# A change to a kernel

A Trainium2 kernel in Tile. Each change is traced through the code before it is run; then its result is given, and at the end why.

## The inputs

From the reference program:

~~~python
D_MODEL = 1024
BATCH = 1
SEQ = 2048
DEPTH = 1
DEC_BATCH = 1
DEC_SEQ = 64
PAST_LEN = 512
CHUNK = 64
N_ATT_HEADS = 8
HEAD_DIM = 64
D_ATT = N_ATT_HEADS * HEAD_DIM
D_SSM = D_MODEL - D_ATT
D_MIX = D_ATT + D_SSM
SSM_GROUP = 16
N_SSM_GROUPS = D_SSM // SSM_GROUP
SSM_STATE = 64
D_FF = ((8 * D_MODEL + 3 * 256 - 1) // (3 * 256)) * 256
D_IN = 3 * D_ATT + N_ATT_HEADS + D_SSM
Q_BLOCK = 128
FORGET_BIAS_INIT = 2.0
EPS = 1e-6
kernel_name = "fox_s5_hybrid_stream_step"
~~~

The reference program's inputs, by name, type and shape:

~~~text
x_prompt: float32 [1, 2048, 1024]
x_sample: float32 [1, 64, 1024]
c_prompt: float32 [1, 1024]
c_sample: float32 [1, 1024]
cache_k: float32 [1, 1, 8, 512, 64]
cache_v: float32 [1, 1, 8, 512, 64]
cache_logf: float32 [1, 1, 8, 512]
state_ssm_re: float32 [1, 1, 32, 64]
state_ssm_im: float32 [1, 1, 32, 64]
w_ada: float32 [1, 1024, 6144]
b_ada: float32 [1, 6144]
g_pre_mix: float32 [1, 1024]
g_post_mix: float32 [1, 1024]
g_pre_ffn: float32 [1, 1024]
g_post_ffn: float32 [1, 1024]
w_in: float32 [1, 1024, 2056]
b_forget: float32 [1, 8]
ssm_a_re: float32 [1, 32, 64]
ssm_a_im: float32 [1, 32, 64]
ssm_log_dt: float32 [1, 32]
ssm_b_re: float32 [1, 32, 64, 16]
ssm_b_im: float32 [1, 32, 64, 16]
ssm_c_re: float32 [1, 32, 16, 64]
ssm_c_im: float32 [1, 32, 16, 64]
ssm_d: float32 [1, 512]
w_glu: float32 [1, 512, 512]
w_out: float32 [1, 1024, 1024]
w_gate: float32 [1, 1024, 2816]
w_up: float32 [1, 1024, 2816]
w_down: float32 [1, 2816, 1024]
~~~

## The kernel

This version passes the check below. Parts that the changes do not touch are left out, as marked.

~~~python
import math
from contextlib import ExitStack
import concourse.bass as bass
import concourse.tile as tile
from concourse import mybir
from concourse._compat import with_exitstack
from concourse.masks import make_identity
F32 = mybir.dt.float32
F32R = mybir.dt.float32r
BF = mybir.dt.bfloat16
I32 = mybir.dt.int32
AF = mybir.ActivationFunctionType
OP = mybir.AluOpType
# ... lines 14 to 16 left out
D = 1024
KD = 8
NP = 2048
NS = 64
T = NP + NS
PAST = 512
H = 8
HD = 64
DA = 512
DS = 512
G = 32
P = 64
M = 16
L = 8
FF = 2816
NF = FF // 128
DIN = 2056
EPS = 1e-6
BIG = 3.0e38
# ... lines 36 to 41 stand in the diff
GC = 66
GLU0 = 24
MR = 3
HFB = 3
WV = 12
PB = 3
VF = (0,)
FILL = 1
SIDE = 3
GELU_A = 0.044715
# ... lines 52 to 55 left out
def f32(ap):
    return ap.bitcast(F32)
@with_exitstack
def hybrid_layer(ctx: ExitStack, tc: tile.TileContext, I, O):
    nc = tc.nc
    pe, dve, act, pool, sp = nc.tensor, nc.vector, nc.scalar, nc.gpsimd, nc.sync
    ctx.enter_context(nc.allow_non_contiguous_dma(reason="small strided parameter loads"))
    consts = ctx.enter_context(tc.tile_pool(name="consts", bufs=1))
    dr = ctx.enter_context(tc.tile_pool(name="scratch", bufs=1, space=DRAM))
    def scratch(name, shape):
# ... lines 66 to 72 stand in the diff
    MIX = [scratch(f"MIX{b}", [DA, n]) for b, (_, n) in enumerate(BLK)]
    X1 = scratch("X1", [T, D])
    MIXS = scratch("MIXS", [DS, T])
    HB = [[scratch(f"HB{u}_{i}", [128, 4, n]) for i in range(7)] for u, (_, n) in enumerate(UB)]
    HS = [scratch(f"HS{i}", [NF // 2, 128, UC]) for i in range(7)]
    WDT = [scratch(f"WDT{i}", [NF // 2, 128, 512]) for i in range(4)]
    WST = [scratch(f"WST{m}", [NF // 2, 128, 4, 512]) for m in range(2)]
    HMF = scratch("HMF", [128, KD, T])
    GR = scratch("GR", [2, 2, D])
    ident = consts.tile([128, 128], F32, name="ident")
# ... lines 83 to 96 left out
    def bank(use):
        i = turn.get(use, 0)
        turn[use] = i + 1
        b = plan[use][i % len(plan[use])]
        return psum.tile([128, 512], F32, name=f"bank{b}")
# ... lines 102 to 104 left out
    def split(hi, lo, x, hi_eng=pool, lo_eng=dve):
        hi_eng.tensor_scalar(hi, x, 1.0, 0.0, op0=OP.mult, op1=OP.add)
        lo_eng.tensor_sub(lo, x, f32(hi))
    def wraw(src, a, b):
        raw = raws[-1].tile([128, a, b], F32, name="raw", tag="raw", bufs=raw_bufs[-1])
        sp.dma_start(raw, src)
        return raw
    def wtile(src, a, b, lo_eng=dve):
        ring = rings[-1]
        raw = wraw(src, a, b)
# ... lines 115 to 130 left out
    sk = p1.enter_context(tc.tile_pool(name="s5k", bufs=1, reuse_waits="tile"))
# ... lines 132 to 161 left out
    def ada_vec(v, gname=None, exact=False, halves=(0, 1)):
        ada = adap[0]
        for half in halves:
            c0 = v * D + half * 512
            pm = None
            for jj in range(4):
                src = w_ada[:, 2 * jj:2 * jj + 2, c0:c0 + 512]
# ... lines 169 to 200 left out
            if v not in (2, 5):
                dst = (gs if v in (1, 4) else sh)[v // 3]
# ... lines 203 to 207 left out
    def s5_powers(sk, sa):
        n_ = [0]
        def sm(shape, dt=F32):
            n_[0] += 1
            return sa.tile(shape, dt, name=f"sm{n_[0]}")
        lr, li, ldt = sm([G, P]), sm([G, P]), sm([G, 1])
        sp.dma_start(lr, I["ssm_a_re"])
        sp.dma_start(li, I["ssm_a_im"])
        sp.dma_start(ldt, I["ssm_log_dt"].rearrange("o g -> g o"))
        def expm1(x, shape, plus=0.0):
            k = sm(shape)
            dve.tensor_scalar(k, x, 1.0 / LN2, 12582912.0, op0=OP.mult, op1=OP.add)
            dve.tensor_scalar(k, k, 12582912.0, None, op0=OP.subtract)
            dve.tensor_scalar(k, k, -126.0, 127.0, op0=OP.max, op1=OP.min)
            r = sm(shape)
            c1 = 0.693359375
            dve.scalar_tensor_tensor(r, k, -c1, x, op0=OP.mult, op1=OP.add)
            dve.scalar_tensor_tensor(r, k, c1 - LN2, r, op0=OP.mult, op1=OP.add)
            q = sm(shape)
            dve.tensor_scalar(q, r, 1.0 / math.factorial(9), None, op0=OP.mult)
            for n in range(8, 0, -1):
                dve.scalar_tensor_tensor(q, q, 1.0 / math.factorial(n), r, op0=OP.add, op1=OP.mult)
            ki = sm(shape, I32)
            dve.tensor_scalar(ki, k, 127.0, 8388608.0, op0=OP.add, op1=OP.mult)
            p2 = ki.bitcast(F32)
            dve.tensor_mul(q, q, p2)
            dve.scalar_tensor_tensor(q, p2, plus - 1.0, q, op0=OP.add, op1=OP.add)
            return q
        dt = expm1(ldt, [G, 1], 1.0)
        xr, th = sm([G, P]), sm([G, P])
        dve.tensor_scalar(xr, lr, dt, None, op0=OP.mult)
        dve.tensor_scalar(th, li, dt, None, op0=OP.mult)
        em1 = expm1(xr, [G, P])
        er = sm([G, P])
        dve.tensor_scalar(er, em1, 1.0, None, op0=OP.add)
        k = sm([G, P])
        dve.tensor_scalar(k, th, 1.0 / (2 * math.pi), 12582912.0, op0=OP.mult, op1=OP.add)
        dve.tensor_scalar(k, k, 12582912.0, None, op0=OP.subtract)
        c1, c2 = 6.28125, 2029.0 / 1048576.0
        y = sm([G, P])
        dve.scalar_tensor_tensor(y, k, -c1, th, op0=OP.mult, op1=OP.add)
        dve.scalar_tensor_tensor(y, k, -c2, y, op0=OP.mult, op1=OP.add)
        dve.scalar_tensor_tensor(y, k, -(2 * math.pi - c1 - c2), y, op0=OP.mult, op1=OP.add)
        dve.tensor_scalar(y, y, 3.1415925, -3.1415925, op0=OP.min, op1=OP.max)
        sn, s2 = sm([G, P]), sm([G, P])
        act.activation(sn, y, AF.Sin)
# ... lines 254 to 261 stand in the diff
        dve.tensor_add(nr, nr, em1)
        dve.tensor_add(nr, nr, cm1)
        dve.tensor_scalar(ar, nr, 1.0, None, op0=OP.add)
        den, t1 = sm([G, P]), sm([G, P])
        dve.tensor_mul(den, lr, lr)
        dve.tensor_mul(t1, li, li)
        dve.tensor_add(den, den, t1)
        dve.reciprocal(den, den)
        t2 = sm([G, P])
        dve.tensor_mul(t1, nr, lr)
        dve.tensor_mul(t2, ai, li)
        dve.tensor_add(t1, t1, t2)
        dve.tensor_mul(wr, t1, den)
        dve.tensor_mul(t1, ai, lr)
# ... lines 276 to 284 stand in the diff
        dve.memset(pi_[:, 0], 0.0)
# ... lines 286 to 295 stand in the diff
            dve.tensor_mul(u2[:, :n], a_im, b_im)
            dve.tensor_sub(ore, u1[:, :n], u2[:, :n])
            dve.tensor_mul(u1[:, :n], a_re, b_im)
            dve.tensor_mul(u2[:, :n], a_im, b_re)
            dve.tensor_add(oim, u1[:, :n], u2[:, :n])
        for n in (1, 2, 4):
            bre = pr[:, n:n + 1].to_broadcast([128, n, G])
# ... lines 303 to 321 stand in the diff
        for t, nm in ((br, "ssm_b_re"), (bi, "ssm_b_im")):
            for gh in range(2):
                sp.dma_start(t[gh * 64:gh * 64 + 64], I[nm].rearrange("(k a) p m -> a p k m", a=2)[gh])
        bb, cc = (sk.tile([128, 2, G // 2, M], F32, name=nm) for nm in ("bb", "cc"))
        tt = sa.tile(big, F32, name="tt")
        wr, wi = (ww[:, i, :, None].to_broadcast(big) for i in range(2))
        pool.tensor_mul(bb[:, 0], wr, br)
        pool.tensor_mul(tt, wi, bi)
        pool.tensor_sub(bb[:, 0], bb[:, 0], tt)
        pool.tensor_mul(bb[:, 1], wr, bi)
        pool.tensor_mul(tt, wi, br)
        pool.tensor_add(bb[:, 1], bb[:, 1], tt)
        for q in range(4):
            cl = sa.tile([128, 2, P], F32, name="cl")
            sp.dma_start(cl[:, 0], I["ssm_c_re"].rearrange("g m p -> (g m) p")[q * 128:(q + 1) * 128])
            sp.dma_start(cl[:, 1], I["ssm_c_im"].rearrange("g m p -> (g m) p")[q * 128:(q + 1) * 128])
            pt = bank("tp")[:, :128]
            tr(pt, cl.rearrange("c a p -> c (a p)"))
            pv = pt.rearrange("p (k a m) -> p a k m", a=2, m=M)
            for gh in range(2):
                for ri in range(2):
                    dve.tensor_copy(cc[gh * 64:gh * 64 + 64, ri, 4 * q:4 * q + 4], pv[ri * 64:ri * 64 + 64, gh])
# ... lines 344 to 379 stand in the diff
    ones8 = res1.tile([H, 512], F32, name="ones8")
    f_prev = [None]
    fill = []
    s5gen = [None]
    def filler(n=1):
        for _ in range(n):
            while fill:
                g = fill.pop(0)
                try:
                    next(g)
# ... lines 390 to 393 left out
    def tiles_of(b):
        t0, n = BLK[b]
        return list(range(t0 // 128, t0 // 128 + (n + 127) // 128))
    def col_tile(hi, lo, hm, m, chunks):
        hmh, hml = hm
        accs = [bank("mm")[:m, :cn] for _, cn in chunks]
        terms = [(hi, hmh), (hi, hml), (lo, hmh)] if lo is not None else [(hi, hmh), (hi, hml)]
        for k in range(KD):
            for q, (w, x) in enumerate(terms):
                for acc, (c0, cn) in zip(accs, chunks):
                    pe.matmul(acc, w[:, k, :], x[k][:, c0:c0 + cn], start=k == 0 and q == 0,
                              stop=k == KD - 1 and q == len(terms) - 1)
        return accs
    def p1a():
        wk = p1a_.enter_context(tc.tile_pool(name="wk1a", bufs=2, reuse_waits="tile"))
        wup = p1a_.enter_context(tc.tile_pool(name="wu", bufs=1, reuse_waits="tile"))
        sa = p1a_.enter_context(tc.tile_pool(name="s5a", bufs=1, reuse_waits="tile"))
        xs = {}
        def x_prep(b):
            for t in tiles_of(b):
                src, r = tok_rows(I["x_prompt"], I["x_sample"], t)
                xt = wk.tile([128, D], F32, name="xt")
                sp.dma_start(xt[:r], src)
                xs[t] = wk.tile([128, D], F32, name="xs", bufs=5)
# ... lines 418 to 422 left out
        def log_sigmoid(x, shape):
            def tmp(nm):
                return wk.tile([128, 5, H], F32, name=nm, bufs=1)[:shape[0], :shape[1]]
# ... lines 426 to 440 left out
        def forget(b, gall):
            t0, n = BLK[b]
# ... lines 443 to 468 left out
        def past_decay():
            prev = None
            for c0 in (256, 0):
                cl = wk.tile([H, 288], F32, name="pcl", bufs=1)
                sp.dma_start(cl[:, 1:257], I["cache_logf"][:, c0:c0 + 256])
                suf = wk.tile([H, 288], F32, name="fs", bufs=2)
# ... lines 475 to 478 left out
                dve.tensor_tensor_scan(suf[:, 255::-1], ones8[:, :256], cl[:, 256:0:-1], suf[:, 256:257],
                                       op0=OP.mult, op1=OP.add)
                prev = suf
                neg = wk.tile([H, 288], F32, name="png", bufs=1)
                dve.tensor_scalar(neg[:, :256], suf[:, 1:257], -1.0, None, op0=OP.mult)
                sp.dma_start(FS[:, c0:c0 + 256], neg[:, :256])
# ... lines 485 to 489 left out
        def hm_prep(b, hm):
            t0, n = BLK[b]
            tiles = tiles_of(b)
            for j in range(KD):
                hm[0].append(hm_tile(b, j, True))
                hm[1].append(hm_tile(b, j, False))
                hf = wk.tile([128, 576], F32, name="hf")
                pt = bank("mm")
# ... lines 498 to 500 left out
                if n > 512:
                    pt = bank("mm")
                    tr(pt[:, :64], xs[16][:64, j * 128:(j + 1) * 128])
                    act.activation(hf[:, 512:576], pt[:, :64], AF.Identity, scale=gs[0][:, j, 1:2],
                                   bias=sh[0][:, j, 1:2])
                split(hm[0][j][:, :n], hm[1][j][:, :n], hf[:, :n])
                if b < NB - 1:
                    sp.dma_start(HMF[:, j, t0:t0 + n], hf[:, :n])
                yield
        for half in range(2):
            for v, gname in ((0, None), (1, "g_pre_mix")):
                for _ in ada_vec(v, gname, True, (half,)):
                    pass
# ... lines 514 to 522 stand in the diff
        split(wg[:, :, 0:H], wg[:, :, 32:32 + H], wgr)
        sp.dma_start(bfg, I["b_forget"].rearrange("o h -> h o"))
        pool.memset(ones8, 1.0)
        wu = []
        for ui in range(4):
            c = 3 * DA + H + ui * 128
            raw = wraw(w_in[:, :, c:c + 128], KD, 128)
            hi = wup.tile([128, KD, 128], F32R, name=f"wuh{ui}")
            lo = wup.tile([128, KD, 128], F32R, name=f"wul{ui}")
            act.activation(hi, raw, AF.Copy)
# ... lines 533 to 536 left out
        for b in range(NB):
            t0, n = BLK[b]
            tiles = tiles_of(b)
            chunks = chunks_of(n)
            for _ in prep_:
# ... lines 542 to 544 left out
            if b + 1 < NB:
                for _ in x_prep(b + 1):
                    pass
                prep_ = hm_prep(b + 1, nxt)
            accs = col_tile(wg, None, hm, 64, chunks)
            gall = wk.tile([H, 576], F32, name="gx", bufs=1)
            for acc, (c0, cn) in zip(accs, chunks):
                gl = wk.tile([H, 576], F32, name="gl", bufs=1)[:, :cn]
                act.activation(gl, acc[32:32 + H], AF.Copy)
                dve.scalar_tensor_tensor(gall[:, c0:c0 + cn], acc[0:H], bfg, gl, op0=OP.add, op1=OP.add)
            fgen = forget(b, gall)
            for ui in range(4):
# ... lines 557 to 568 stand in the diff
                past_decay()
            if b + 1 < NB:
                hm = nxt
# ... lines 572 to 579 stand in the diff
        def outer(k2, n, pw_, v, sign):
            shp = [128, 2, n, M]
            o = s5.tile([128, 2, 2, L + 1, M], F32, name="oc", bufs=1)[:, :, :, :n]
            t = s5.tile([128, 2, 2, L + 1, M], F32, name="ot", bufs=1)[:, :, :, :n]
            pr, pi_ = (pw_[:, i, :, :, None].to_broadcast(shp) for i in range(2))
            vr, vi = (v[:, i, k2, None, :].to_broadcast(shp) for i in range(2))
            dve.tensor_mul(o[:, 0], pr, vr)
            dve.tensor_mul(t[:, 0], pi_, vi)
            dve.tensor_mul(o[:, 1], pr, vi)
            dve.tensor_mul(t[:, 1], pi_, vr)
            dve.tensor_sub(o[:, 0], o[:, 0], t[:, 0])
            if sign > 0:
                dve.tensor_add(o[:, 1], o[:, 1], t[:, 1])
            else:
                dve.scalar_tensor_tensor(o[:, 1], o[:, 1], -1.0, t[:, 1], op0=OP.mult, op1=OP.subtract)
            return o
        def asplit(hi, lo, v):
            act.activation(hi, v, AF.Copy)
            dve.tensor_sub(lo, v, f32(hi))
        pair = {}
        def front(u, st):
# ... lines 601 to 607 stand in the diff
            ur = pair["ur"][:, 4 * (u % 2):4 * (u % 2) + 4]
            ba = outer(k2, L, pw[:, :, k2, L - 1::-1], bb, 1)
            pt = bank("s5p")
            for ri in range(2):
                for gp in range(2):
                    n = 2 * ri + gp
                    tr(pt[:, n * 128:(n + 1) * 128], ba[:, ri, gp].rearrange("p s m -> p (s m)"))
            bh = s5.tile([128, 4, 128], F32R, name="bh")
            bl = s5.tile([128, 4, 128], F32R, name="bl")
# ... lines 617 to 635 stand in the diff
            cl = s5.tile([128, 2, 2, 128], F32R, name="cl", bufs=2)
            for ri in range(2):
                asplit(ch[:, ri], cl[:, ri], ca[:, ri, :, 1:, :].rearrange("p g t m -> p g (t m)"))
            tz = s5.tile([128, 2, 4, 128], F32R, name="tz", bufs=2)
            khl = s5.tile([M, 2, 4, 256], F32R, name="khl")
            pool.memset(f32(khl[:, :, :, 0:128]), 0.0)
            kk = s5.tile([M, 4, 128], F32, name="kk")
            for gh in range(2):
                r = slice(gh * 64, gh * 64 + 64)
                pool.tensor_copy(bz[r, :, :, gh * 32:gh * 32 + M], bb[r, :, k2, :])
            pk = bank("s5p")[:64, :256].rearrange("p (g n) -> p g n", g=2)
            for gp in range(2):
                for ri in range(2):
                    pe.matmul(pk[:, gp], bz[:, ri, gp, :],
                              ca[:, ri, gp, 0:L, :].rearrange("p t m -> p (t m)"), start=ri == 0, stop=ri == 1)
            for gh in range(2):
                act.activation(kk[:, gh::2], pk[gh * 32:gh * 32 + M], AF.Copy)
            for g in range(4):
                dve.scalar_tensor_tensor(kk[:, g, 0:M], ident[:M, :M], dcol[:, g0 + g:g0 + g + 1], kk[:, g, 0:M],
                                         op0=OP.mult, op1=OP.add)
            asplit(khl[:, 0, :, 128:], khl[:, 1, :, 128:], kk)
# ... lines 657 to 662 stand in the diff
            g0, k0 = 4 * u, 2 * u
# ... lines 664 to 711 stand in the diff
            zt = pair["zt"]
# ... lines 713 to 719 stand in the diff
                for ri in range(2):
# ... lines 721 to 731 stand in the diff
                                 zt[s * M:(s + 1) * M])
            yield
        st = {}
        yield from front(0, st)
# ... lines 736 to 744 stand in the diff
        for i in range(4):
            tr(pt[:G // 2, i * 128:(i + 1) * 128], fin[:, i // 2, i % 2])
        act.activation(fo.rearrange("k a p -> k (a p)"), pt[:G // 2], AF.Copy)
        for i, nm in enumerate(("re_prompt", "im_prompt", "re_sample", "im_sample")):
            sp.dma_start(O["new_ssm_" + nm].rearrange("(k a) p -> k (a p)", a=2), fo[:, i])
    def qkv(wk, b, hm):
        t0, n = BLK[b]
        tiles = tiles_of(b)
        chunks = chunks_of(n)
        if hm is None:
            hm = ([], [])
            for j in range(KD):
                hf = wk.tile([128, 576], F32, name="hf", tag="kr")
                sp.dma_start(hf[:, :n], HMF[:, j, t0:t0 + n])
                hm[0].append(hmp.tile([128, 576], F32R, name="hmh"))
                hm[1].append(hmp.tile([128, 576], F32R, name="hml"))
                act.activation(hm[0][j][:, :n], hf[:, :n], AF.Copy)
                dve.tensor_sub(hm[1][j][:, :n], hf[:, :n], f32(hm[0][j][:, :n]))
        def v_out(t, acc):
            r = 128 if t < 16 else 64
            vr = wk.tile([128, H, HD], F32, name="vr", bufs=1)
            act.activation(vr[:r].rearrange("p h d -> p (h d)"), acc, AF.Copy)
            vs = wk.tile([128, H, 2, HD], F32R, name="vs", bufs=1)
            act.activation(vs[:r, :, 0, :], acc.rearrange("p (h d) -> p h d", h=H), AF.Copy)
# ... lines 769 to 774 left out
        def qk_tiles():
            for ctile in (0, 4, 1, 5, 2, 6, 3, 7):
# ... lines 777 to 780 left out
                hl = wk.tile([128, 2, 576], F32R, name="hl")
                kr = wk.tile([128, 576], F32, name="kr", tag="kr") if is_k else None
                sc = 1.0 if is_k else -0.125
                for acc, (c0, cn) in zip(accs, chunks):
                    s = slice(c0, c0 + cn)
# ... lines 786 to 789 left out
                dst = (KHL if is_k else QHL)[ctile % 4]
# ... lines 791 to 807 left out
        def v_tiles():
            filler(FILL + (b < 3))
            accs = {t: bank("mm") for t in tiles}
            for kk in range(4):
                hi, lo = wtile(w_in[:, 2 * kk:2 * kk + 2, 2 * DA:3 * DA], 2, 512)
                for kj in range(2):
                    k = 2 * kk + kj
                    for t in tiles:
                        q = t * 128 - t0
                        r = 128 if t < 16 else 64
                        xh, xl = hm[0][k][:, q:q + r], hm[1][k][:, q:q + r]
# ... lines 819 to 830 left out
    hm3, pw, vecs, scan = p1a()
    p1a_.close()
    with ExitStack() as p1b:
        wkb = p1b.enter_context(tc.tile_pool(name="wk1b", bufs=2, reuse_waits="tile"))
        s5 = p1b.enter_context(tc.tile_pool(name="s5u", bufs=1, reuse_waits="tile"))
# ... lines 836 to 875 left out
    def glu():
# ... lines 877 to 882 left out
        for b in range(nb):
# ... lines 884 to 894 left out
            for o in range(4):
# ... lines 896 to 902 left out
                for hf in range(2):
                    ps = bank("pt")[:, :4 * GC]
# ... lines 905 to 934 left out
    at = p2.enter_context(tc.tile_pool(name="att", bufs=2, reuse_waits="tile"))
# ... lines 936 to 939 left out
    def scores(h, qb, st, rows):
# ... lines 941 to 951 left out
        sp.dma_start(fb, bass.AP(tensor=FP.tensor, offset=FP[h, cs].offset, ap=[[0, 128], [1, 512]]))
# ... lines 953 to 956 left out
        for i in range(4):
# ... lines 958 to 962 left out
            for c0 in range(0, nk, 512):
                cn = min(512, nk - c0)
                ps = bank("qk")
                for s0 in range(0, cn, 512):
                    kb = (c0 + s0) // 512
                    sn = min(512, cn - s0)
# ... lines 969 to 981 left out
            for c0 in range(0, nk, 1024):
                cn = min(1024, nk - c0)
# ... lines 984 to 993 left out
    def values(h, qb, st, rows):
# ... lines 995 to 998 left out
        for kt in range(nkt):
# ... lines 1000 to 1008 left out
            c0 = d * 128
# ... lines 1010 to 1021 left out
            c0 = min(c0, 256)
# ... lines 1023 to 1033 left out
    def sample_head(h):
# ... lines 1035 to 1038 left out
        src = I["cache_k"][h].rearrange("(t p) d -> p t d", p=128)
# ... lines 1040 to 1059 left out
        sp.dma_start(fb, bass.AP(tensor=FS.tensor, offset=FS[h].offset, ap=[[0, 64], [1, NK]]))
        row = fb
        mx = None
        for part, (c0, cn) in enumerate(((0, 288), (288, 288))):
            ps = bank("qk")
# ... lines 1065 to 1084 left out
        pr = at.tile([128, 5, NS], F32, name="spr", bufs=1)
# ... lines 1086 to 1108 left out
        for _ in ys:
            pass
        for _ in xs:
            pass
    def mix_half(mp, t, half, bufs, mr=None, th_=None, tl_=None):
        r = 128 if t < 16 else 64
        b, q = (t // 4, t % 4 * 128) if t < 16 else (3, 512)
        src = MIX[b][:, q:q + r] if half == 0 else MIXS[:, t * 128:t * 128 + r]
# ... lines 1117 to 1122 left out
        if t == 16:
            tl_ = None
            dst = th_[:, :, 64:128]
        else:
            tl_ = tl_ if mp is None else mp.tile([128, 4, 128], F32R, name="ml", bufs=bufs)
            dst = tl_
# ... lines 1129 to 1133 left out
    for _ in range(GLU0):
# ... lines 1135 to 1144 left out
            side.append(wo_half(wop2, 1, lambda: wop2.tile([128, D], F32, name="wr", bufs=2), pool))
# ... lines 1146 to 1151 left out
    m_in = wop2.tile([128, D], F32, name="wr", bufs=2)
    m_hl = wop2.tile([128, 2, 4, 128], F32R, name="wr", bufs=2)
    mix0 = mix_half(None, OT[0], 1, 1, m_in[:, :512].rearrange("p (k t) -> p k t", k=4), m_hl[:, 0], m_hl[:, 1])
    for g in (*side, pend):
        for _ in g:
# ... lines 1157 to 1170 left out
    wk = p3.enter_context(tc.tile_pool(name="wk3", bufs=2, reuse_waits="tile"))
    sml = p3.enter_context(tc.tile_pool(name="sml3", bufs=8, reuse_waits="tile"))
    wop1 = p3.enter_context(tc.tile_pool(name="wout1", bufs=1, reuse_waits="tile"))
# ... lines 1174 to 1179 left out
    def out_half(t, half, parts, accs):
        th_, tl_ = parts
        for k in range(4):
            oh, ol = wo[4 * half + k]
            for dh in range(2):
                ds = slice(dh * 512, (dh + 1) * 512)
                last = half == 0 and k == 3
# ... lines 1187 to 1191 left out
    def out_norm(t, accs):
# ... lines 1193 to 1195 left out
        src, _ = tok_rows(I["x_prompt"], I["x_sample"], t)
        sp.dma_start(xt[:r], src)
        ss2 = sml.tile([128, 2], F32, name="ss2")
        sq = wk.tile([128, D], BF, name="sq", bufs=1)
# ... lines 1200 to 1253 left out
    def prep(u, i, lo_eng, pool_):
# ... lines 1255 to 1257 left out
        bh, bl = (b[:, :, :n] for b in blk[i])
# ... lines 1259 to 1267 left out
    def weight_sums(fp, raws_):
        src, work = [], []
# ... lines 1270 to 1291 left out
    def weight(i, m, fp):
        v = wsp[0].tile([128, 4, 128], F32, name="wv")
        f0 = fp * 256
        if i in (0, 2, 5):
            k0, f = ((0, f0), (4, f0), (4, f0 + 128))[(0, 2, 5).index(i)]
# ... lines 1297 to 1313 left out
    for _ in wo_half(wop1, 0, lambda: wk.tile([128, D], F32, name="xt"), dve):
        pass
    sp.dma_start(g1, bass.AP(tensor=GR.tensor, offset=GR[0, 0].offset, ap=[[0, 128], [1, D]]))
    pre, late = [], None
    parts[OT[0], 0] = mix_half(mp, OT[0], 0, 3)
    for i, t in enumerate(OT):
        if i + 1 < len(OT):
            t2 = OT[i + 1]
# ... lines 1322 to 1344 left out
    for n_, (wh, wl) in enumerate(pre):
        bh, bl = blk[n_ // 2]
        acc = bank("up")[:, :384]
# ... lines 1348 to 1370 left out
    def ffn_pair(u, fp, after, src_w):
        c0, n = UB[u]
# ... lines 1373 to 1376 left out
        for i, role in enumerate("ababcbc"):
            bh, bl = (b[:, :, :n] for b in blk[i])
# ... lines 1379 to 1431 left out
    for u in range(3):
        for fp in range(NF // 2):
            if u and fp % 2 == u - 1:
                down_sums(fp)
            if u == 2 and fp == NF // 2 - 2:
                graw = g8_tile()
                for j in range(2):
                    gr = g8.tile([128, 2048], F32R, name="g8")
                    wr, hr = (graw[:, (2 * j + k) * 512:(2 * j + k + 1) * 512] for k in range(2))
# ... lines 1441 to 1468 left out
    wdp = p5.enter_context(tc.tile_pool(name="wd", bufs=6, reuse_waits="tile"))
    hdp = p5.enter_context(tc.tile_pool(name="hd", bufs=6, reuse_waits="tile"))
    op_ = p5.enter_context(tc.tile_pool(name="o5", bufs=1, reuse_waits="tile"))
    wk = p5.enter_context(tc.tile_pool(name="wk5", bufs=1, reuse_waits="tile"))
# ... lines 1473 to 1481 left out
    for grp in range(2):
        pairs = PAIRS[4 * grp:4 * grp + 4] + ([((0,), (1,))] if grp else [])
        c0, w_ = (0, 512) if grp == 0 else (512, 544)
# ... lines 1485 to 1490 left out
        for i in range(7):
            accs = [bank("up") if len(pairs) < 5 or p < 4 else bank("up")[:64] for p in range(len(pairs))]
            for j in range(NF // 2):
                if pre_d:
                    wh, wl, hh, hl = pre_d.pop(0)
                else:
                    wr = wdp.tile([128, 512], F32, name="wr")
# ... lines 1498 to 1520 left out
            for p, (acc, (ta, tb)) in enumerate(zip(accs, pairs)):
# ... lines 1522 to 1543 left out
                for t, last in ((tb, 5), (ta, 6)):
                    if i != last:
                        continue
                    src, dst, gv, r = rows_of(t)
# ... lines 1548 to 1550 left out
                    sq = wk.tile([128, D], BF, name="sq", bufs=1)
# ... lines 1552 to 1578 left out
def kernel(**inputs):
# ... lines 1580 to 1583 left out
    arrays, I, O = {}, {}, {}
    for name, shape in _IN.items():
        a = np.ascontiguousarray(inputs[name]).reshape(shape)
        arrays[f"in_{name}"] = a
        I[name] = nc.dram_tensor(f"in_{name}", shape, F32, kind="ExternalInput").ap()
    for name, (shape, _) in _OUT.items():
        O[name] = nc.dram_tensor(f"out_{name}", shape, F32, kind="ExternalOutput").ap()
# ... lines 1591 to 1594 left out
~~~

## The check

Each version is built for the chip and then run in the instruction-level simulator with its race detector on. The run must end, and the outputs must be finite and agree with the reference within bounds. A version can fail by a data race, a semaphore race, a deadlock, NaN or inf, wrong values, a read of memory that it has not written, or a refusal by the build. The simulator fills memory that was never written with NaN and refuses most reads of bytes that still belong to an earlier tile. Tile gives a tile its slot at its first write; tiles of one tag take their slots in the order in which the code first writes them, while other ready work may be reordered; a deadlock over slots is found when the kernel is built.

## Change 1, to the kernel above

~~~diff
--- before.py
+++ after.py
@@ -36,6 +36,10 @@
 NB = 4
 BLK = [(0, 512), (512, 512), (1024, 512), (1536, 576)]
 CH = T // L
+CP = NP // L
+CW = CH + 2
+TI = 16
+TN = TI + 1
 UB = [(0, 384), (384, 384), (768, 288)]
 UC = T // 2
 OT = (0, 3, 1, 4, 2, 5, 6, 9, 7, 10, 8, 11, 12, 14, 13, 15, 16)
@@ -66,7 +70,7 @@
         return dr.tile(shape, F32, name=name)
     QHL, KHL = ([scratch(f"{n}{i}", [2, 128, T]) for i in range(4)] for n in ("QHL", "KHL"))
     VHL = scratch("VHL", [17, 128, H, 2, HD])
-    US = scratch("US", [DS, L, CH])
+    US = scratch("US", [DS, L, CW])
     ZS = scratch("ZS", [DS, L, CH])
     FP = scratch("FP", [H, NP])
     FS = scratch("FS", [H, PAST + NS])
@@ -254,8 +258,8 @@
         act.activation(s2, y, AF.Sin, scale=0.5)
         cm1 = sm([G, P])
         dve.scalar_tensor_tensor(cm1, s2, -2.0, s2, op0=OP.mult, op1=OP.mult)
-        q4 = sm([G, 4, 2, P])
-        ar, ai, wr, wi = (q4[:, n, 0, :] for n in range(4))
+        q4 = sm([G, 7, 2, P])
+        ar, ai, wr, wi, tr8, ti8, er8 = (q4[:, n, 0, :] for n in range(7))
         nr = sm([G, P])
         dve.tensor_mul(ai, er, sn)
         dve.tensor_mul(nr, em1, cm1)
@@ -276,9 +280,25 @@
         dve.tensor_mul(t2, nr, li)
         dve.tensor_sub(t1, t1, t2)
         dve.tensor_mul(wi, t1, den)
+        dve.tensor_scalar(cm1, cm1, 1.0, None, op0=OP.add)
+        for n in range(3):
+            dve.tensor_mul(t1, sn, sn)
+            dve.scalar_tensor_tensor(t2, cm1, 2.0, sn, op0=OP.mult, op1=OP.mult)
+            dve.tensor_mul(cm1, cm1, cm1)
+            dve.tensor_sub(cm1, cm1, t1)
+            sn, t2 = t2, sn
+        dve.tensor_mul(t1, cm1, cm1)
+        dve.tensor_mul(t2, sn, sn)
+        dve.tensor_add(t1, t1, t2)
+        dve.tensor_scalar(t1, t1, -0.5, 1.5, op0=OP.mult, op1=OP.add)
+        dve.tensor_mul(tr8, cm1, t1)
+        dve.tensor_mul(ti8, sn, t1)
+        dve.tensor_mul(t1, er, er)
+        dve.tensor_mul(t1, t1, t1)
+        dve.tensor_mul(er8, t1, t1)
         dve.tensor_copy(q4[:, :, 1, :], q4[:, :, 0, :])
-        pq = bank("tp")[:, :4 * G].rearrange("p (n g) -> p n g", g=G)
-        for n in range(4):
+        pq = bank("tp")[:, :7 * G].rearrange("p (n g) -> p n g", g=G)
+        for n in range(7):
             tr(pq[:, n, :], q4[:, n].rearrange("g a p -> g (a p)"))
         pr, pi_ = sm([128, 9, G]), sm([128, 9, G])
         dve.memset(pr[:, 0], 1.0)
@@ -286,10 +306,15 @@
         dve.tensor_copy(pr[:, 1], pq[:, 0])
         dve.tensor_copy(pi_[:, 1], pq[:, 1])
         ww = sk.tile([128, 2, G // 2], F32, name="ww")
+        r8 = sk.tile([128, G // 2], F32, name="r8")
+        rt = sk.tile([128, 2, G // 2, TN], F32, name="rt")
         for gh in range(2):
             r = slice(gh * 64, gh * 64 + 64)
             dve.tensor_copy(ww[r, 0], pq[r, 2, gh::2])
             dve.tensor_copy(ww[r, 1], pq[r, 3, gh::2])
+            dve.tensor_copy(rt[r, 0, :, 1], pq[r, 4, gh::2])
+            dve.tensor_copy(rt[r, 1, :, 1], pq[r, 5, gh::2])
+            dve.tensor_copy(r8[r], pq[r, 6, gh::2])
         u1, u2 = sm([128, 4, G]), sm([128, 4, G])
         def cmul(ore, oim, a_re, a_im, b_re, b_im, n):
             dve.tensor_mul(u1[:, :n], a_re, b_re)
@@ -303,19 +328,13 @@
             bim = pi_[:, n:n + 1].to_broadcast([128, n, G])
             cmul(pr[:, n + 1:2 * n + 1], pi_[:, n + 1:2 * n + 1], pr[:, 1:n + 1], pi_[:, 1:n + 1],
                  bre, bim, n)
-        hs = sm([128, 2, 8, G])
-        dve.tensor_copy(hs[:, 0, 0], pr[:, 8])
-        dve.tensor_copy(hs[:, 1, 0], pi_[:, 8])
-        for n in range(7):
-            cmul(hs[:, 0, n + 1:n + 2], hs[:, 1, n + 1:n + 2], hs[:, 0, n:n + 1], hs[:, 1, n:n + 1],
-                 hs[:, 0, n:n + 1], hs[:, 1, n:n + 1], 1)
         pw = sk.tile([128, 2, G // 2, L + 1], F32, name="pw")
         for gh in range(2):
             r = slice(gh * 64, gh * 64 + 64)
             for j in range(L + 1):
                 dve.tensor_copy(pw[r, 0, :, j], pr[r, j, gh::2])
                 dve.tensor_copy(pw[r, 1, :, j], pi_[r, j, gh::2])
-        return ww, hs, pw
+        return ww, (r8, rt), pw
     def s5_vectors(sk, sa, ww):
         big = [128, G // 2, M]
         br, bi = (sa.tile(big, F32, name=nm) for nm in ("b_re", "b_im"))
@@ -344,36 +363,41 @@
         dcol = sk.tile([M, G], F32, name="dcol")
         sp.dma_start(dcol, I["ssm_d"].rearrange("o (g m) -> m (o g)", m=M))
         return bb, cc, dcol
-    def s5_scan_powers(sk, sa, hs_pow):
-        a8r = sk.tile([128, 8, G // 2], F32, name="a8r")
-        a8i = sk.tile([128, 2, 8, G // 2], F32, name="a8i")
-        p8r = sk.tile([128, G // 2, 8], F32, name="p8r")
-        p8i = sk.tile([128, G // 2, 2, 8], F32, name="p8i")
+    def s5_rotations(sk, sa, rt):
+        ru = sk.tile([128, 2, G // 2, TN], F32, name="ru")
         h0t = sk.tile([128, 2, G // 2], F32, name="h0t")
         for gh in range(2):
-            r = slice(gh * 64, gh * 64 + 64)
-            gsl = slice(gh, G, 2)
-            dve.tensor_copy(a8r[r], hs_pow[r, 0, :, gsl])
-            dve.tensor_scalar(a8i[r, 0], hs_pow[r, 1, :, gsl], -1.0, None, op0=OP.mult)
-            dve.tensor_copy(a8i[r, 1], hs_pow[r, 1, :, gsl])
             for k, nm in enumerate(("state_ssm_re", "state_ssm_im")):
-                sp.dma_start(h0t[r, k], I[nm].rearrange("(k a) p -> a p k", a=2)[gh])
-        dve.tensor_copy(p8r[:, :, 0], a8r[:, 0])
-        dve.tensor_copy(p8i[:, :, 1, 0], a8i[:, 1, 0])
-        t1 = sa.tile([128, G // 2, 4], F32, name="pt1")
-        t2 = sa.tile([128, G // 2, 4], F32, name="pt2")
-        for n in (1, 2, 4):
-            bre = p8r[:, :, n - 1:n].to_broadcast([128, G // 2, n])
-            bim = p8i[:, :, 1, n - 1:n].to_broadcast([128, G // 2, n])
-            xr, xi = p8r[:, :, 0:n], p8i[:, :, 1, 0:n]
-            dve.tensor_mul(t1[:, :, :n], xr, bre)
-            dve.tensor_mul(t2[:, :, :n], xi, bim)
-            dve.tensor_sub(p8r[:, :, n:2 * n], t1[:, :, :n], t2[:, :, :n])
-            dve.tensor_mul(t1[:, :, :n], xr, bim)
-            dve.tensor_mul(t2[:, :, :n], xi, bre)
-            dve.tensor_add(p8i[:, :, 1, n:2 * n], t1[:, :, :n], t2[:, :, :n])
-        dve.tensor_scalar(p8i[:, :, 0, :], p8i[:, :, 1, :], -1.0, None, op0=OP.mult)
-        return a8r, a8i, p8r, p8i, h0t
+                sp.dma_start(h0t[gh * 64:gh * 64 + 64, k], I[nm].rearrange("(k a) p -> a p k", a=2)[gh])
+        t1 = sa.tile([128, G // 2, TN], F32, name="pt1")
+        t2 = sa.tile([128, G // 2, TN], F32, name="pt2")
+        def powers(t):
+            dve.memset(t[:, 0, :, 0], 1.0)
+            dve.memset(t[:, 1, :, 0], 0.0)
+            for n in (1, 2, 4, 8):
+                bre, bim = (t[:, i, :, n:n + 1].to_broadcast([128, G // 2, n]) for i in range(2))
+                xr, xi = (t[:, i, :, 1:n + 1] for i in range(2))
+                a, b_ = t1[:, :, :n], t2[:, :, :n]
+                dve.tensor_mul(a, xr, bre)
+                dve.tensor_mul(b_, xi, bim)
+                dve.tensor_sub(t[:, 0, :, n + 1:2 * n + 1], a, b_)
+                dve.tensor_mul(a, xr, bim)
+                dve.tensor_mul(b_, xi, bre)
+                dve.tensor_add(t[:, 1, :, n + 1:2 * n + 1], a, b_)
+                yield
+            dve.tensor_mul(t1, t[:, 0], t[:, 0])
+            dve.tensor_mul(t2, t[:, 1], t[:, 1])
+            dve.tensor_add(t1, t1, t2)
+            dve.tensor_scalar(t1, t1, -0.5, 1.5, op0=OP.mult, op1=OP.add)
+            for i in range(2):
+                dve.tensor_mul(t[:, i], t[:, i], t1)
+            yield
+        def make():
+            yield from powers(rt)
+            for i in range(2):
+                dve.tensor_copy(ru[:, i, :, 1], rt[:, i, :, TI])
+            yield from powers(ru)
+        return ru, h0t, make()
     w_in = I["w_in"].rearrange("(j p) n -> p j n", p=128)
     wg = res1.tile([128, KD, 64], F32R, name="wg")
     bfg = res1.tile([H, 1], F32, name="bfg")
@@ -514,9 +538,10 @@
             if half == 0:
                 for _ in x_prep(0):
                     pass
-                ww, hs_pow, pw = s5_powers(sk, sa)
+                ww, (r8, rt), pw = s5_powers(sk, sa)
                 vecs = s5_vectors(sk, sa, ww)
-                scan = s5_scan_powers(sk, sa, hs_pow)
+                ru, h0t, rots = s5_rotations(sk, sa, rt)
+                scan = (r8, rt, ru, h0t)
         pool.memset(f32(wg), 0.0)
         wgr = wk.tile([128, KD, H], F32, name="wgr", bufs=1)
         sp.dma_start(wgr, w_in[:, :, 3 * DA:3 * DA + H])
@@ -557,12 +582,23 @@
                 next(fgen, None)
                 for _ in range((0, 1, 2, 2)[ui]):
                     next(prep_, None)
+                if b in (1, 2):
+                    for _ in range(2):
+                        next(rots, None)
                 hi, lo = wu[ui]
                 accs = col_tile(hi, lo, hm, 128, chunks)
-                ut = wk.tile([128, L, 72], F32, name="ut")
+                nu = n // L + (2 if n > 512 else 0)
+                ut = wk.tile([128, L, 74], F32, name="ut")
+                if n > 512:
+                    pool.memset(ut[:, :, 64:66], 0.0)
                 for acc, (c0, cn) in zip(accs, chunks):
-                    act.activation(ut[:, :, c0 // L:(c0 + cn) // L], acc.rearrange("p (c s) -> p s c", s=L), AF.Copy)
-                sp.dma_start(US[ui * 128:(ui + 1) * 128, :, t0 // L:(t0 + n) // L], ut[:, :, :n // L])
+                    av = acc.rearrange("p (c s) -> p s c", s=L)
+                    u0, u1 = c0 // L, (c0 + cn) // L
+                    um = min(u1, 64)
+                    act.activation(ut[:, :, u0:um], av[:, :, :um - u0], AF.Copy)
+                    if u1 > um:
+                        act.activation(ut[:, :, um + 2:u1 + 2], av[:, :, um - u0:], AF.Copy)
+                sp.dma_start(US[ui * 128:(ui + 1) * 128, :, t0 // L:t0 // L + nu], ut[:, :, :nu])
             for _ in fgen:
                 pass
             if b == 0:
@@ -572,8 +608,7 @@
         return hm, pw, vecs, scan
     def s5_units(s5, pw, vecs, scan):
         bb, cc, dcol = vecs
-        a8r, a8i, p8r, p8i, h0t = scan
-        SC = CH // 8
+        r8, rt, ru, h0t = scan
         fin = s5.tile([128, 2, 2, G // 2], F32, name="fin")
         bz = s5.tile([128, 2, 2, 64], F32, name="bz")
         pool.memset(bz, 0.0)
@@ -601,7 +636,7 @@
             g0 = 4 * u
             k2 = slice(2 * u, 2 * u + 2)
             if u % 2 == 0:
-                pair["ur"] = s5.tile([128, 8, CH], F32, name="ur")
+                pair["ur"] = s5.tile([128, 8, CW], F32, name="ur")
                 for s in range(L):
                     sp.dma_start(pair["ur"][s * M:(s + 1) * M],
                                  US.rearrange("(g m) s c -> s m g c", m=M)[s, :, g0:g0 + 8, :])
@@ -617,19 +652,9 @@
             for ri in range(2):
                 w = slice(ri * 64, ri * 64 + 64)
                 asplit(bh[:, :, w], bl[:, :, w], pt[:, ri * 256:ri * 256 + 256].rearrange("p (g n) -> p g n", g=4))
-            uh = s5.tile([128, 4, CH], F32R, name="uh", bufs=2)
-            ul = s5.tile([128, 4, CH], F32R, name="ul", bufs=2)
+            uh = s5.tile([128, 4, CW], F32R, name="uh", bufs=2)
+            ul = s5.tile([128, 4, CW], F32R, name="ul", bufs=2)
             asplit(uh, ul, ur)
-            yield
-            x = s5.tile([128, 2, 2, 1 + CH], F32, name="sx", bufs=2)
-            for g in range(4):
-                gp, gh = divmod(g, 2)
-                ps = bank("s5p")[:, :CH]
-                pe.matmul(ps, bh[:, g], uh[:, g], start=True, stop=False)
-                pe.matmul(ps, bh[:, g], ul[:, g], start=False, stop=False)
-                pe.matmul(ps, bl[:, g], uh[:, g], start=False, stop=True)
-                for ri in range(2):
-                    act.activation(x[gh * 64:gh * 64 + 64, ri, gp, 1:], ps[ri * 64:ri * 64 + 64], AF.Copy)
             yield
             ca = outer(k2, L + 1, pw[:, :, k2], cc, -1)
             ch = s5.tile([128, 2, 2, 128], F32R, name="ch", bufs=2)
@@ -657,6 +682,16 @@
             for t in range(L):
                 w = slice(128 - M * t, 256 - M * t)
                 sp.dma_start(f32(tz[t * M:(t + 1) * M]), f32(khl[:, :, :, w]))
+            yield
+            x = s5.tile([128, 2, 2, 1 + CW], F32, name="sx")
+            for g in range(4):
+                gp, gh = divmod(g, 2)
+                ps = bank("s5p")[:, :CW]
+                pe.matmul(ps, bh[:, g], uh[:, g], start=True, stop=False)
+                pe.matmul(ps, bh[:, g], ul[:, g], start=False, stop=False)
+                pe.matmul(ps, bl[:, g], uh[:, g], start=False, stop=True)
+                for ri in range(2):
+                    act.activation(x[gh * 64:gh * 64 + 64, ri, gp, 1:], ps[ri * 64:ri * 64 + 64], AF.Copy)
             st[u] = (ch, cl, tz, uh, ul, x)
             yield
         def back(u, st):
@@ -664,48 +699,46 @@
             k2 = slice(k0, k0 + 2)
             ch, cl, tz, uh, ul, x = st.pop(u)
             xd = x[:, :, :, 1:]
-            xv = xd.rearrange("p r g (c i) -> p r g c i", i=8)
-            cm = s5.tile([128, 2, 2, 2, SC], F32, name="cm")
-            def cmac(dst, src, src_sw, kpow, n):
-                shp = [128, 2, 2, n]
-                a, b_ = cm[:, 0, :, :, :n], cm[:, 1, :, :, :n]
-                pool.tensor_mul(a, src, a8r[:, None, kpow, k2, None].to_broadcast(shp))
-                pool.tensor_mul(b_, src_sw, a8i[:, :, kpow, k2, None].to_broadcast(shp))
-                pool.tensor_add(a, a, b_)
-                pool.tensor_add(dst, dst, a)
-            for i in range(1, 8):
-                cmac(xv[:, :, :, :, i], xv[:, :, :, :, i - 1], xv[:, ::-1, :, :, i - 1], 0, SC)
-            yield
-            e = s5.tile([128, 2, 2, SC], F32, name="se")
-            pool.memset(e[:, :, :, 0], 0.0)
-            pool.tensor_copy(e[:, :, :, 1:SC - 1], xv[:, :, :, 0:SC - 2, 7])
-            pool.tensor_copy(e[:, :, :, SC - 1], h0t[:, :, k2])
-            for st_ in range(5):
-                d = 1 << st_
-                n = SC - 2 - d
-                cmac(e[:, :, :, 1 + d:SC - 1], e[:, :, :, 1:SC - 1 - d], e[:, ::-1, :, 1:SC - 1 - d], 3 + st_, n)
-            yield
-            shp = [128, SC, 8]
-            tt = s5.tile([128, 2, 2, CH], F32, name="stt")
+            shp = [128, 2, TN, TI]
+            tab = [s5.tile([128, 2, TN * TI], F32, name=nm) for nm in ("tc", "ts")]
+            tv = [t.rearrange("p g (c i) -> p g c i", i=TI) for t in tab]
+            tm = s5.tile([128, 2, 2, L + 1, M], F32, name="ot", bufs=1)
+            tm = tm.rearrange("p a b c d -> p (a b c d)")[:, :2 * TN * TI].rearrange("p (g c i) -> p g c i", g=2, i=TI)
+            cr, ci = (ru[:, i, k2, :, None].to_broadcast(shp) for i in range(2))
+            fr_, fi = (rt[:, i, k2, None, :TI].to_broadcast(shp) for i in range(2))
+            pool.tensor_mul(tv[0], cr, fr_)
+            pool.tensor_mul(tm, ci, fi)
+            pool.tensor_sub(tv[0], tv[0], tm)
+            pool.tensor_mul(tv[1], cr, fi)
+            pool.tensor_mul(tm, ci, fr_)
+            pool.tensor_add(tv[1], tv[1], tm)
+            for t in tab:
+                pool.tensor_copy(t[:, :, CP + 2:CW + 1], t[:, :, 0:CH - CP + 1])
+            pool.memset(x[:, :, :, 0], 0.0)
+            pool.tensor_copy(x[:, :, :, CP + 2], h0t[:, :, k2])
+            shp = [128, 2, 2, CW]
+            tcb, tsb = (t[:, None, :, 1:CW + 1].to_broadcast(shp) for t in tab)
+            def rotate(eng, back):
+                m = s5.tile([128, 2, 2, CW], F32, name="stt")
+                eng.tensor_mul(m, xd[:, ::-1], tsb)
+                eng.tensor_mul(xd, xd, tcb)
+                (eng.tensor_sub if back else eng.tensor_add)(xd[:, 0], xd[:, 0], m[:, 0])
+                (eng.tensor_add if back else eng.tensor_sub)(xd[:, 1], xd[:, 1], m[:, 1])
+            rotate(pool, False)
             for ri in range(2):
                 for gp in range(2):
-                    k = k0 + gp
-                    a = tt[:, 0, gp].rearrange("p (c i) -> p c i", i=8)
-                    b_ = tt[:, 1, gp].rearrange("p (c i) -> p c i", i=8)
-                    pool.tensor_mul(a, e[:, ri, gp, :, None].to_broadcast(shp), p8r[:, k:k + 1, :].to_broadcast(shp))
-                    pool.tensor_mul(b_, e[:, 1 - ri, gp, :, None].to_broadcast(shp),
-                                   p8i[:, k:k + 1, ri, :].to_broadcast(shp))
-                dve.tensor_add(tt[:, 0], tt[:, 0], tt[:, 1])
-                dve.tensor_add(xd[:, ri], xd[:, ri], tt[:, 0])
-            last = NP // L
-            pool.tensor_copy(fin[:, 0, :, k2], x[:, :, :, last])
-            pool.tensor_copy(fin[:, 1, :, k2], x[:, :, :, CH])
-            pool.memset(x[:, :, :, 0], 0.0)
-            pool.tensor_copy(x[:, :, :, last], h0t[:, :, k2])
-            xh = s5.tile([128, 2, 2, CH], F32R, name="xh", tag="stt")
-            xl = s5.tile([128, 2, 2, CH], F32R, name="xl")
+                    a = r8[:, k0 + gp:k0 + gp + 1]
+                    for c0, cn, init in ((1, CP, 0.0), (CP + 3, CH - CP, x[:, ri, gp, CP + 2:CP + 3])):
+                        v = x[:, ri, gp, c0:c0 + cn]
+                        dve.tensor_tensor_scan(v, a.to_broadcast([128, cn]), v, init, op0=OP.mult, op1=OP.add)
+            yield
+            rotate(dve, True)
+            pool.tensor_copy(fin[:, 0, :, k2], x[:, :, :, CP])
+            pool.tensor_copy(fin[:, 1, :, k2], x[:, :, :, CW])
+            xh = s5.tile([128, 2, 2, CW], F32R, name="xh", tag="stt")
+            xl = s5.tile([128, 2, 2, CW], F32R, name="xl")
             for ri in range(2):
-                asplit(xh[:, ri], xl[:, ri], x[:, ri, :, :CH])
+                asplit(xh[:, ri], xl[:, ri], x[:, ri, :, :CW])
             yield
             if u % 2 == 0:
                 pair["zt"] = s5.tile([128, 8, CH], F32, name="zt")
@@ -713,7 +746,7 @@
             for g in range(4):
                 gp, gh = divmod(g, 2)
                 r = slice(gh * 64, gh * 64 + 64)
-                ps = bank("s5p")[:, :CH]
+                ps = bank("s5p")[:, :CW]
                 pe.matmul(ps, tz[:, 0, g], uh[:, g], start=True, stop=False)
                 pe.matmul(ps, tz[:, 0, g], ul[:, g], start=False, stop=False)
                 pe.matmul(ps, tz[:, 1, g], uh[:, g], start=False, stop=False)
@@ -721,11 +754,13 @@
                     pe.matmul(ps, ch[r, ri, gp], xh[r, ri, gp], start=False, stop=False)
                     pe.matmul(ps, ch[r, ri, gp], xl[r, ri, gp], start=False, stop=False)
                     pe.matmul(ps, cl[r, ri, gp], xh[r, ri, gp], start=False, stop=ri == 1)
-                sq = s5.tile([128, CH], F32, name="sq")
+                sq = s5.tile([128, CW], F32, name="sq")
                 act.activation(sq, ps, AF.Square, scale=math.sqrt(GELU_A))
                 dve.scalar_tensor_tensor(sq, sq, 1.0, ps, op0=OP.add, op1=OP.mult)
                 act.activation(sq, sq, AF.Tanh, scale=GELU_B)
-                dve.scalar_tensor_tensor(zt[:, 4 * (u % 2) + g], sq, 1.0, ps, op0=OP.add, op1=OP.mult)
+                for c0, cn, w in ((0, CP, 0), (CP, CH - CP, 2)):
+                    dve.scalar_tensor_tensor(zt[:, 4 * (u % 2) + g, c0:c0 + cn], sq[:, c0 + w:c0 + w + cn], 1.0,
+                                             ps[:, c0 + w:c0 + w + cn], op0=OP.add, op1=OP.mult)
             if u % 2:
                 for s in range(L):
                     sp.dma_start(ZS.rearrange("(g m) s c -> s m g c", m=M)[s, :, g0 - 4:g0 + 4, :],
@@ -736,9 +771,11 @@
         for u in range(8):
             bk = back(u, st)
             fr = front(u + 1, st) if u < 7 else iter(())
-            for _ in range(4):
-                next(bk, None)
-                next(fr, None)
+            for i in range(4):
+                if i != 2:
+                    next(bk, None)
+                if i < 3:
+                    next(fr, None)
                 yield
         fo = s5.tile([G // 2, 4, 128], F32, name="fo", tag="zt")
         pt = bank("s5p")
~~~

### Trace

1. Hunks in order.
 - Constants: CP = 2048/8 = 256, CW = 264+2 = 266, TI = 16, TN = 17.
 - `US` widens to 266 columns; `ZS` stays at 264.
 - `s5_powers`: `q4` goes from 4 to 7 vectors, with an angle-doubling loop, `pq` of 7·32 = 224 columns, new `r8` and `rt`, and `hs` removed.
 - `s5_scan_powers` becomes `s5_rotations`: `ru`, `h0t`, and a generator `rots` stepped in blocks 1 and 2.
 - `p1a`: `ut` has 74 columns, with a gap at 64:66 in the last block.
 - `s5_units`: `ur`, `uh`, `ul`, `xh`, `xl`, `sq` have 266 columns, and `x` has 267. `x` drops to one slot and is written later in `front`.
 - `back`: new tags `tc` and `ts`, shared tags `ot` and `stt`, two rotations, and hardware scans.
 - Driver: `back` gets 3 steps and `front` gets 3.

2. Is the doubling right? `cm1` is cos−1 and its last old use is `dve.tensor_add(nr, nr, cm1)`, earlier in the code, so +1 gives cos. Each trip gives t1 = s², t2 = 2cs, c = c²−s², then swaps `sn` and `t2`. Three trips reach 8θ. `ai` has already consumed the old `sn`. The norm factor 1.5−0.5|z|² is a first-order correction towards 1. `er8` is er², er⁴, er⁸. All seven slots of `q4` are written before `tensor_copy(q4[:, :, 1, :], ...)`. 224 fp32 columns fit one PSUM bank of 512. Correct.

3. Does `powers` cover 17 columns? Column 1 comes from `pq` for `rt`, and column 0 from memset. n=1 writes 2; n=2 writes 3:5; n=4 writes 5:9; n=8 writes 9:17. All of 0..16 exist before `dve.tensor_mul(t1, t[:, 0], t[:, 0])`. `ru` column 1 is rt[16] = e^{i·16φ}, φ = 8θ. The generator stops after 5 pieces for `rt` and 5 for `ru`. `next(rots, None)` runs 2·4·2 = 16 times, so the tenth piece is reached in block 2. Scratch `pt1` and `pt2` are in `s5a`, which lives until `p1a_.close()`, after every block. `rt`, `ru`, `r8` are in `s5k` and survive. No reader precedes a writer.

4. `US` columns. Blocks 0 to 2 write 0:64, 64:128, 128:192. Block 3 has nu = 72+2 = 74 and writes 192:266, so all 266 are covered. In `ut`, prompt is 0:64, the gap 64:66 is zeroed by `pool.memset`, and sample goes to 66:74. With chunks (0,288),(288,288), the second has u0=36, um=64, u1=72: it writes 36:64 from 28 columns and 66:74 from `av` 28:36. Would a chunk at 512 make the first slice empty? The body of `chunks_of` is left out, so this stays unestablished. `min(u1, 64)` with a second copy fits a straddling chunk. GpSimd touches only SBUF here.

5. Single-slot `x`: can `front(u+1)` write it while `back(u)` still needs it? `front` yields after `asplit(uh, ul, ur)`, after the `tz` DMAs, and after `x`. `back` yields after the scans, after `asplit(xh...)`, and at the end. Driver: i=0 back piece 1, front piece 1; i=1 back piece 2 (last reads of x, through `asplit`), front piece 2; i=2 front piece 3 (new x); i=3 back piece 3, which reads only `xh`, `xl`, `ch`, `cl`, `tz`, `uh`, `ul`. The first write of the new x follows every read of the old in code order. No slot cycle.

6. Other shared tags. `bh` and `bl` (one slot) are written in front piece 1 and read in piece 3 of the same unit; the next unit's write comes later. `uh`, `ul`, `ch`, `cl`, `tz` have two slots: unit u+1 takes the second while back piece 3 of unit u reads the first, and u+2 starts afterwards. `ot`: `tm` is finished inside back piece 1, before front piece 1 calls `outer`. Its 2·2·9·16 = 576 elements hold 2·17·16 = 544. `stt`: m, m, then `xh`; `xh` is first written after the second m is consumed, and its matmul reads at i=3 precede the next m. `tc` and `ts` are read last in piece 2. These close too.

7. Table and rotation. tv[c,i] = ru[c]·rt[i] = e^{iφ(16c+i)}, 272 entries, all written. The copy puts 0:9 into 258:267, equal lengths and disjoint. x index p uses tab[p], p = 1..266, through `1:CW + 1`. Forward: m0 = im·s, m1 = re·s; re·c + m0, im·c − m1, which is multiplication by e^{−iα}. Backward flips both signs. With g_p = h_p·e^{−iφp}, the recurrence g_p = r⁸g_{p−1} + rotated input matches op0 mult, op1 add.

8. Segment edges. The prompt scan covers 1..256 from 0.0. The sample scan covers 259..266 from x[258], which is `h0t` times tab[258] = 1 with sine 0, so unchanged. Could x[257] contaminate it? It lies outside both scans, and gap inputs are zero. The state before chunk j is x[j]: sample chunk 258 reads x[258] = h0. `fin` takes x[256] and x[266], the states after the last prompt and sample chunks. `zt` takes 0:256 from ps 0:256 and 256:264 from ps 258:266. Indices agree.

9. Operand legality. `a.to_broadcast([128, cn])` is a [128,1] view at step 0. The scan output lies exactly over its second input, with no shift, so the skill page's partial-overlap warning (VectorE: DVE Perf Modes) does not apply: it concerns a single-source op in 2-port mode whose output is shifted. A float initial value is new among printed lines, and the Trainium skill does not say how the builder takes it; the sample scan passes a one-column operand as the passing scan does. `xd[:, ::-1]` against `tsb` has at most three free dims. Pairs of SBUF inputs of the new DVE and GpSimd instructions start at partition 0. New matmuls are 266 columns, within one bank.

10. Is DVE following DVE in place ordered? `rotate(dve, True)` follows the scans, and its ops read what the previous ones wrote. The page warns that DRAIN alone does not protect such reads; these are tracked tiles outside any critical section, and their overlapping x views are in the access history from which the semaphores come. GpSimd's `rotate` to DVE's scan crosses engines through the same x.

11. Space. In the unit pool, per partition: x 2·4240 → 4272, tables +4352, cm and se about −1584, wider tiles about +290; the net is roughly −1.2 KB. `s5k` grows by 2·2176+64−3072 = 1344 B and `s5a` by about 1.2 KB. The growth is small and the total is not printed.

12. Accuracy. Could table phase error reach the output? The same entries rotate in and out, so a linear phase error becomes only the error of 8θ itself; the rest is a few fp32 roundings amplified by at most tens, around 1e-6. Magnitudes are renormalised. Finite and small.

13. Weighing. No certain fault is found. Residual risks are the hidden `chunks_of`, the space total, and the in-place scan with a float initial value. The riskiest new access is single-slot `x`; `if i != 2: next(bk, None)` and `if i < 3: next(fr, None)` place its new write after the old reads. The forecast is a pass.

Verdict before the run: it passes the check (chance of passing: 83 in 100).

### Result

The version passed the check. It also gave the right result on a Trainium2 chip.

## Why change 1 passed

A near version read memory that it had not written, or went out of bounds:

~~~text
RuntimeError: Attempt to read data for sbuf tensor ut_1870 (id: 339) accessed memory that's partially uninitialized
~~~

From that version to this one:

~~~diff
--- before.py
+++ after.py
@@ -593,6 +593,10 @@
                     pool.memset(ut[:, :, 64:66], 0.0)
                 for acc, (c0, cn) in zip(accs, chunks):
-                    u0 = c0 // L + (2 if c0 >= 512 else 0)
-                    act.activation(ut[:, :, u0:u0 + cn // L], acc.rearrange("p (c s) -> p s c", s=L), AF.Copy)
+                    av = acc.rearrange("p (c s) -> p s c", s=L)
+                    u0, u1 = c0 // L, (c0 + cn) // L
+                    um = min(u1, 64)
+                    act.activation(ut[:, :, u0:um], av[:, :, :um - u0], AF.Copy)
+                    if u1 > um:
+                        act.activation(ut[:, :, um + 2:u1 + 2], av[:, :, um - u0:], AF.Copy)
                 sp.dma_start(US[ui * 128:(ui + 1) * 128, :, t0 // L:t0 // L + nu], ut[:, :, :nu])
             for _ in fgen:
@@ -736,5 +740,4 @@
             for ri in range(2):
                 asplit(xh[:, ri], xl[:, ri], x[:, ri, :, :CW])
-            yield
             yield
             if u % 2 == 0:
~~~

The easiest place to break was the last block's `ut`: 74 columns, with a zeroed gap at 64:66 and the sample chunks at 66:74, filled from matmul chunks whose cuts need not fall on the gap. Block 3 has n = 576, and `sp.dma_start(US[...], ut[:, :, :nu])` reads all 74.

The near version shifted a whole chunk by two only `if c0 >= 512`. Its message says that a read of `ut` met partially uninitialized bytes. Had a chunk started at 512, that form would have filled 0:64 and 66:74 and left nothing unwritten. So a chunk crosses 512. With the likely cuts (0,288),(288,288), the second chunk went to 36:72, over the gap, and left 72:74 unwritten. `chunks_of` is not printed, so the exact cuts are likely, not shown.

This version splits at the gap: `um = min(u1, 64)`, then `ut[:, :, um + 2:u1 + 2]`. For those cuts it writes 36:64 and 66:74, and the memset supplies 64:66. The rule comes from the message: every byte that the DMA reads must have been written. The zero gap also separates the two sequences, and `x[:, :, :, CP + 2]` is reseeded from `h0t`.

The trace in hindsight. The forecast was right. Step 4 decided it: it ran the straddling chunk and found 36:64 and 66:74 written.

Step 11's "wider tiles about +290" is 288 B with slots padded to 32 B (`ur` 64, `uh` and `ul` 128, `stt` 32, `xl` 32, `sq` 32); its net of about −1.2 KB holds.

Step 4 rested on the left-out `chunks_of`; the near message settles that a chunk crosses 512, so no empty slice arises there. Step 12's error size was an estimate. The pass settles the space total, the float initial value and the accuracy within the check's bounds; the chip result was right too. Step 13 ranked single-slot `x` first, while the gap in `ut` is where the near version broke.

To carry over. When a change inserts gap columns into a tile filled chunk by chunk, run the chunk that crosses the gap and check that the written columns cover everything the following DMA reads.
